# A change to a kernel

A Trainium2 kernel in raw Bass. Each change is traced through the code before it is run; then its result is given, and at the end why.

## The inputs

From the reference program:

~~~python
D_MODEL = 1024
BATCH = 1
SEQ = 1024
DEPTH = 1
D_MIX = D_MODEL
GLA_WIDTH = D_MIX // 2
GLA_HEADS = 4
GLA_DV = GLA_WIDTH // GLA_HEADS
GLA_DK = GLA_DV // 2
GLA_GATE_RANK = 16
GLA_TAU = 16.0
GLA_CHUNK = 16
DIFF_WIDTH = D_MIX - GLA_WIDTH
DIFF_HEADS = 4
DIFF_DV = DIFF_WIDTH // DIFF_HEADS
DIFF_DK = DIFF_DV // 2
Q_BLOCK = 128
REL_BUCKETS = 32
REL_MAX_DIST = 128
N_GROUPS = 4
EXPERTS_PER_GROUP = 8
N_EXPERTS = N_GROUPS * EXPERTS_PER_GROUP
TOP_K = 2
D_EXPERT = 512
ROW_BLOCK = 128
EPS = 1e-6
GLA_QK = GLA_HEADS * GLA_DK
GLA_V = GLA_HEADS * GLA_DV
DIFF_QK = DIFF_HEADS * 2 * DIFF_DK
DIFF_V = DIFF_HEADS * DIFF_DV
SPLIT_SIZES = (GLA_QK, GLA_QK, GLA_V, GLA_V, GLA_GATE_RANK, DIFF_QK, DIFF_QK, DIFF_V)
IN_COLS = 2 * GLA_QK + 2 * GLA_V + GLA_GATE_RANK + 2 * DIFF_QK + DIFF_V
kernel_name = 'hybrid_gla_diffattn_hiermoe'
_drawn_inputs = setup_inputs
def setup_inputs(seed: int = 0) -> dict:
    key = jax.random.key(seed)
    ks = jax.random.split(key, 24)
    f32 = jnp.float32
    def nrm(k, shape, scale):
        return jax.random.normal(k, shape, f32) * scale
    def gain(k, shape):
        return 1.0 + nrm(k, shape, 0.02)
    L = DEPTH
    return {
        'x': nrm(ks[0], (BATCH, SEQ, D_MODEL), 1.0),
        'rel_bias': nrm(ks[1], (REL_BUCKETS, DIFF_HEADS), 0.2),
        'norm1_g': gain(ks[2], (L, D_MODEL)),
        'w_in': nrm(ks[3], (L, D_MODEL, IN_COLS), D_MODEL ** -0.5),
        'gla_wa2': nrm(ks[4], (L, GLA_GATE_RANK, GLA_QK), GLA_GATE_RANK ** -0.5),
        'gla_ba': nrm(ks[5], (L, GLA_QK), 0.01),
        'gla_onorm_g': gain(ks[6], (L, GLA_DV)),
        'diff_qnorm_g': gain(ks[7], (L, DIFF_DK)),
        'diff_knorm_g': gain(ks[8], (L, DIFF_DK)),
        'diff_lq1': nrm(ks[9], (L, DIFF_DK), 0.1),
        'diff_lk1': nrm(ks[10], (L, DIFF_DK), 0.1),
        'diff_lq2': nrm(ks[11], (L, DIFF_DK), 0.1),
        'diff_lk2': nrm(ks[12], (L, DIFF_DK), 0.1),
        'diff_subln_g': gain(ks[13], (L, DIFF_DV)),
        'w_out': nrm(ks[14], (L, D_MIX, D_MODEL), D_MIX ** -0.5),
        'norm2_g': gain(ks[15], (L, D_MODEL)),
        'moe_wg': nrm(ks[16], (L, D_MODEL, N_GROUPS), D_MODEL ** -0.5),
        'moe_bg': nrm(ks[17], (L, N_GROUPS), 0.01),
        'moe_we': nrm(ks[18], (L, D_MODEL, N_EXPERTS), D_MODEL ** -0.5),
        'moe_be': nrm(ks[19], (L, N_EXPERTS), 0.01),
        'moe_w1': nrm(ks[20], (L, N_EXPERTS, D_MODEL, D_EXPERT), D_MODEL ** -0.5),
        'moe_w3': nrm(ks[21], (L, N_EXPERTS, D_MODEL, D_EXPERT), D_MODEL ** -0.5),
        'moe_w2': nrm(ks[22], (L, N_EXPERTS, D_EXPERT, D_MODEL), D_EXPERT ** -0.5),
    }
def setup_inputs(seed=0):
    import zlib
    import numpy as np
    out = dict(_drawn_inputs(seed))
    spreads = {}
    factors = {'gla_ba': 8.0,
     'gla_onorm_g': 10.887,
     'diff_knorm_g': 2.703,
     'diff_lq1': 3.679,
     'diff_lk1': 5.705,
     'diff_subln_g': 8.842,
     'moe_bg': 21.143,
     'moe_be': 13.865,
     'diff_lk2': 5.018,
     'norm2_g': 4.009}
    for name, (base, spread) in spreads.items():
        noise = np.random.default_rng([zlib.crc32(name.encode()), seed]).standard_normal(out[name].shape)
        drawn = base * np.exp(spread * noise) if base else spread * noise
        out[name] = jnp.asarray(drawn.astype(out[name].dtype))
    for name, factor in factors.items():
        out[name] = (out[name] * factor).astype(out[name].dtype)
    return out
~~~

## The kernel

This version passes the check below. Parts that the changes do not touch are left out, as marked.

~~~python
import math
from contextlib import ExitStack
import numpy as np
import concourse.bass as bass
from concourse import mybir
F32 = mybir.dt.float32
F32R = mybir.dt.float32r
BF16 = mybir.dt.bfloat16
U32 = mybir.dt.uint32
I32 = mybir.dt.int32
ALU = mybir.AluOpType
ACT = mybir.ActivationFunctionType
AX = mybir.AxisListType
P = 128
SEQ = 1024
D = 1024
T = SEQ // P
KD = D // P
# ... lines 19 to 32 left out
CAP = 96
MORE = -(-SEQ // CAP) - 1
REL = 3 * P
CW = 256
CHUNKS_E, WC = 6, 2048
# ... lines 38 to 40 left out
def buckets():
# ... lines 42 to 44 left out
    large = exact + (np.log(np.maximum(n, exact).astype(np.float32) / np.float32(exact))
                     / np.float32(math.log(MAX_DIST / exact)) * np.float32(BUCKETS - exact)).astype(np.int32)
    b = np.where(n < exact, n, np.minimum(large, BUCKETS - 1))
# ... lines 48 to 57 stand in the diff
    def sb(name, shape, dt=F32, kib=None):
        size = math.prod(shape[1:]) * mybir.dt.size(dt)
        size = -(-size // 32) * 32
        if kib is None:
            kib = at[0] / 1024
            at[0] += size
        assert kib * 1024 + size <= END * 1024, (name, kib, size)
        return nc.alloc_sbuf_tensor_at(f"{stage}_{name}", shape, dt, offset=int(kib * 1024))
# ... lines 66 to 68 left out
    def sem(name):
        sems.append(nc.alloc_semaphore(f"{stage}_{name}"))
        return sems[-1]
# ... lines 72 to 76 left out
def build(nc, a):
    with ExitStack() as top:
# ... lines 79 to 84 left out
        s = {
            "rel_dram": dram("rel_dram", [HD, REL]), "xn2_dram": dram("xn2_dram", [SEQ, D]),
# ... lines 87 to 102 left out
            "place": place("place", [P, NE, T]), "iota_slot": place("iota_slot", [P, CAP]),
            "counts": place("counts", [1, NE + 1], I32),
            "raw_pair": [[nc.alloc_sbuf_tensor_at(f"w_raw{u}{j}", [P, 2, WC], F32, offset=RAW_PAIRS[u][j] * 1024)
                          for j in range(3)] for u in range(2)],
            "raw_in": [[nc.alloc_semaphore(f"raw_in{u}{c}") for c in range(CHUNKS_E)] for u in range(2)],
        }
        with ExitStack() as c:
            tools = mem(nc, c, "main", top)
            front = stage_front(nc, a, s, tools)
            experts = stage_experts(nc, a, s, tools, front)
            with nc.Block() as block:
                @block.sync
                def _(sp):
                    front["sync"](sp)
                    experts["sync"](sp)
                @block.tensor
                def _(pe):
                    front["tensor"](pe)
# ... lines 121 to 133 left out
        with ExitStack() as c:
            experts["overflow"](mem(nc, c, "overflow", top)[2])
            nc.clear_and_free_semaphores([done for each in s["raw_in"] for done in each])
# ... lines 137 to 147 left out
N = HD * T
# ... lines 149 to 162 left out
def stage_front(nc, a, s, tools):
    sb, ps, sem = tools
# ... lines 165 to 235 left out
    before, ones = sb("before", [P, P], BF16, kib=19.5), sb("ones", [P, P], BF16, kib=19.75)
# ... lines 237 to 243 left out
    top_at, at = sb("top_at", [P, 8], U32, kib=223.6875), sb("at", [P, 2], kib=223.71875)
# ... lines 245 to 247 left out
    raw, wl, wh = s["slot_raw"], s["slot_low"], s["slot_high"]
# ... lines 249 to 268 left out
    w_high, w_low = sem("w_high"), sem("w_low")
# ... lines 270 to 294 left out
    g_scored, kdT_ready, chosen, g_o_mm = sem("g_scored"), sem("kdT_ready"), sem("chosen"), sem("g_o_mm")
    g_taken, state_ready = sem("g_taken"), sem("state_ready")
    g_squared, g_summed, g_rstd = sem("g_squared"), sem("g_summed"), sem("g_rstd")
    gated, g_normed = sem("gated"), sem("g_normed")
    turned_mm, o_high, o_low = sem("turned_mm"), sem("o_high_ready"), sem("o_low_ready")
    hxT_stored, part_done, out_done, added = sem("hxT_stored"), sem("part_done"), sem("out_done"), sem("added")
    h_squared, h_rstd = sem("h_squared"), sem("h_rstd_ready")
    normed = sem("normed")
    xn_out, h_out = [sem("xn_out0"), sem("xn_out1")], [sem("h_out0"), sem("h_out1")]
    logits_mm, logits_ready = sem("logits_mm"), sem("logits_ready")
    r_made, dve_step, pool_step = sem("route_made"), sem("dve_step"), sem("pool_step")
    gmax_ready, top_ready, member_ready = sem("gmax_ready"), sem("top_ready"), sem("member_ready")
# ... lines 307 to 312 stand in the diff
        dve.wait_ge(dve_step, own["dve"])
    def pool_then(pool, ins):
        own["pool"] += 1
        ins.then_inc(pool_step, 1)
        pool.wait_ge(pool_step, own["pool"])
# ... lines 318 to 362 left out
    first = [sum(groups[:n]) for n in range(N + 1)]
    def shares(dve, t):
        V = nc.vector
        dve.wait_ge(exps_ready, t + 1)
        if t >= 1:
            dve.wait_ge(weighed, t)
# ... lines 369 to 375 left out
    def total_counts():
        nc.vector.tensor_copy(counts[:, 0:NE], pc[0:1, :])
        nc.vector.tensor_reduce(counts[:, NE:NE + 1], pc[0:1, :], AX.X, ALU.max)
    def weights_of(pool, t):
# ... lines 380 to 384 left out
        nc.gpsimd.tensor_copy(rows[:, t, :, 5], weight[:]).then_inc(weighed, 1)
    def sync(sp):
# ... lines 387 to 393 left out
        sp.dma_start(g1[:], a["norm1_g"].to_broadcast([P, D])).then_inc(g1_in, 16)
# ... lines 395 to 445 left out
        def load_hx(t):
            if t >= 2:
                sp.wait_ge(h_out[t % 2], 16 * (t // 2))
# ... lines 449 to 466 left out
        sp.dma_start(g2[:], a["norm2_g"].to_broadcast([P, D])).then_inc(g2_in, 16)
        for n in range(1, T + 1):
            t = n - 1
            if RING <= n + 2 < T:
                load_tile(n + 2)
            elif n == RING + 3:
# ... lines 473 to 481 stand in the diff
            sp.dma_start(xn_rows[t], xn[:, t % 2, :]).then_inc(xn_out[t % 2], 16)
            if t + 2 < T:
                load_hx(t + 2)
    def tensor(pe):
# ... lines 486 to 499 left out
        def product(i, k):
# ... lines 501 to 505 left out
            if t == 0 and k % 4 == 0:
                pe.wait_ge(w_low, 2 * ch + k // 4 + 1)
            hi, lo = wh[ch % 2], wl[ch % 2]
# ... lines 509 to 585 left out
        def values(n):
            h, t = item(n)
            pe.wait_ge(wT_ready, first[n + 1])
# ... lines 589 to 594 left out
        def inner(n):
            u = n % 2
            pe.wait_ge(staged, n + 1)
            if n >= 1:
                pe.wait_ge(state_ready, n + 1)
                pe.wait_ge(g_taken, n)
# ... lines 601 to 613 left out
        def outer(n):
            u, i = n % 2, n % RING
            pe.wait_ge(chosen, n + 1)
            pe.wait_ge(state_ready, n + 1)
# ... lines 618 to 630 left out
            last.then_inc(g_o_mm, 1)
        def turn(kind, t, half=0):
            i = turn_of[kind, t, half]
            if kind == "g":
                pe.wait_ge(g_normed, t + 1)
            elif kind == "x":
                pe.wait_ge(added, 2 * t + half + 1)
# ... lines 638 to 642 left out
            elif i == 0:
                pe.wait_ge(wT_ready, first[N])
# ... lines 645 to 655 left out
        def out_products(t, kind):
            pe.wait_ge(o_low, lows_upto(turn_of[kind, t, 0]))
            if kind == "d":
                if t >= 1:
                    pe.wait_ge(added, 2 * t)
                else:
                    pe.wait_ge(exp_done[0], N)
            for half in range(2):
                if t == 0:
                    pe.wait_ge(w_low, 2 * 6 + 2 if half == 0 else 2 * 7 + (1 if kind == "d" else 2))
# ... lines 666 to 686 left out
        def count(t):
            if t == 0:
                pe.wait_ge(r_made, 3)
# ... lines 690 to 729 left out
        for m in range(STEPS):
# ... lines 731 to 746 left out
            for i in transposed_in.get(m, []):
                if m >= 2:
                    pe.wait_ge(wT_ready, first[m - 1])
# ... lines 750 to 772 left out
    def scalar(act):
# ... lines 774 to 778 left out
        def high(t):
            for j in range(2):
                act.wait_ge(transposed, 2 * t + j + 1)
                nc.scalar.copy(xh[:, 4 * j:4 * j + 4, t * P:(t + 1) * P],
                               pt_ahead[(2 * t + j) % 4]).then_inc(x_high, 1)
        def weight_high(ch, h):
# ... lines 785 to 788 left out
            if ch >= 6:
                nc.scalar.activation(dst, src, ACT.Copy, scale=out_gain[:, h:h + 1]).then_inc(w_high, 1)
            else:
                nc.scalar.copy(dst, src).then_inc(w_high, 1)
# ... lines 793 to 825 left out
        def exps(n):
            nk = (item(n)[1] + 1) * P
            for comp in range(2):
                act.wait_ge(max_ready[comp], n + 1)
                if comp == 0 and n >= 2:
                    act.wait_ge(w_transposed, first[n - 1])
# ... lines 832 to 836 left out
        def copies(n):
            if n >= 1:
                act.wait_ge(o_ready, n)
            for g in range(groups[n]):
                w = min(4, item(n)[1] + 1 - 4 * g)
                act.wait_ge(w_transposed, first[n] + g + 1)
                nc.scalar.copy(wT[:, 4 * g:4 * g + w, :], pt[:, 0:w, :]).then_inc(wT_ready, 1)
# ... lines 844 to 851 left out
        def make_factors(n):
            u, i = n % 2, n % RING
            act.wait_ge(arg_ready, n + 1)
            if n >= 2:
                act.wait_ge(state_ready, n)
# ... lines 857 to 863 left out
        def inner(n):
            act.wait_ge(g_scored, n + 1)
            if n >= 1:
                act.wait_ge(g_o_mm, n)
            nc.scalar.copy(kdT[:], gc[:, 0:2 * P].rearrange("p (j x) -> p j x", j=2)).then_inc(kdT_ready, 1)
        def outer(n):
            act.wait_ge(g_o_mm, n + 1)
            if n >= 1:
                act.wait_ge(g_normed, n)
# ... lines 873 to 875 left out
            last.then_inc(g_taken, 1)
            act.wait_ge(g_taken, n + 1)
# ... lines 878 to 880 left out
        def turned_high(kind, t):
# ... lines 882 to 885 left out
            nc.scalar.copy(oh[:, t % 2, k0:k0 + 4, :], tb[i % 2]).then_inc(o_high, 1)
        def store_hxT(t, half):
# ... lines 888 to 891 left out
            nc.scalar.copy(hxT[:, t % 2, 4 * half:4 * half + 4, :], tb[i % 2]).then_inc(hxT_stored, 1)
        def h_square(t, half):
            act.wait_ge(added, 2 * t + half + 1)
            w = slice(512 * half, 512 * half + 512)
            if t >= 1:
                act.wait_ge(h_squared, 2 * t - 1 + half)
            nc.scalar.activation(hsq[:, w], hx[:, t % 2, w], ACT.Square,
                                 accum_out=h_ss[:, half, t:t + 1]).then_inc(h_squared, 1)
# ... lines 900 to 920 left out
        nc.scalar.copy(glr_w[:, :, :, 0, :], glr_raw[:].unsqueeze(2).to_broadcast([P, KD, 4, GR])).then_inc(
            glr_high, 1)
        for i in range(T, AHEAD):
# ... lines 924 to 926 left out
            if name == "glr":
                act.wait_ge(unit_ready, i + 1)
                nc.scalar.copy(glrT[:, t * 512:t * 512 + 512], bank(i)[0:2 * GR, :]).then_inc(free_act, 1)
            elif name == "z":
# ... lines 931 to 935 left out
            elif name in NORMED:
# ... lines 937 to 971 left out
        for n in range(1, T + 1):
# ... lines 973 to 980 left out
            if n < T:
                for half in range(2):
                    h_square(n - 1, half)
# ... lines 984 to 989 stand in the diff
                    store_hxT(n - 1, half)
        route_exps(T - 1)
    def gpsimd(pool):
        def q_root(i):
# ... lines 994 to 997 left out
            pool_then(pool, nc.gpsimd.tensor_scalar(q_rs[:, m % 2, :], q_ss[:, m % 2, :], EPS * DDK, None, ALU.add))
            nc.gpsimd.tensor_tensor(q_rs[:, m % 2, :], q_rs[:, m % 2, :], s["minus_half"][:],
                                    ALU.pow).then_inc(q_rstd, 1)
        def o_root(n):
# ... lines 1002 to 1008 left out
            pool_then(pool, nc.gpsimd.tensor_tensor(o_rs[:, i:i + 1], o_rs[:, i:i + 1], s["minus_half"][:, 0:1],
# ... lines 1010 to 1018 left out
        for t in range(T):
            pool.wait_ge(squared, t + 1)
            pool_then(pool, nc.gpsimd.tensor_scalar(rs[:, t:t + 1], ss[:, t:t + 1], 1.0 / D, EPS, ALU.mult, ALU.add))
# ... lines 1022 to 1047 left out
        def g_root(n):
# ... lines 1049 to 1051 left out
            pool_then(pool, nc.gpsimd.tensor_scalar(g_rs[:], g_ss[:], EPS * GDV, None, ALU.add))
            nc.gpsimd.tensor_tensor(g_rs[:], g_rs[:], s["minus_half"][:, 0:HG], ALU.pow).then_inc(g_rstd, 1)
        def h_root(t):
            pool.wait_ge(h_squared, 2 * t + 2)
            pool_then(pool, nc.gpsimd.tensor_scalar(h_rs[:, t:t + 1], h_ss[:, 0, t:t + 1], h_ss[:, 1, t:t + 1],
# ... lines 1057 to 1062 stand in the diff
                pool.wait_ge(exps_ready, t)
            nc.gpsimd.tensor_scalar(minus_gmax[:], gmax[:], -1.0, None, ALU.mult).then_inc(minus_ready, 1)
            pool.wait_ge(member_ready, t + 1)
            nc.gpsimd.tensor_scalar(rows[:, t, :, 2], member[:, t % 2, :], -float(NONE), float(NONE), ALU.mult,
                                    ALU.add).then_inc(flagged, 1)
        pool.wait_ge(o_squared, N)
        nc.gpsimd.memset(ones[:], 1.0).then_inc(r_made, 1)
        nc.gpsimd.memset(before[:], 1.0).then_inc(r_made, 1)
        pool.wait_ge(r_made, 2)
        nc.gpsimd.affine_select(out=before[:], in_=before[:], compare_op=ALU.is_gt, fill=0.0, base=0,
                                pattern=[[1, P]], channel_multiplier=-1).then_inc(r_made, 1)
        for dst, pattern, base, mult in ((iota_e, [[1, NE]], 0, 0), (iota_t, [[P, T]], 0, 0),
                                         (iota_p, [[0, 1]], 0, 1), (iota_n, [[P, T]], 0, 1),
                                         (order, [[-1, NG]], NG, 0), (s["iota_slot"], [[1, CAP]], 0, 0)):
            nc.gpsimd.iota(dst[:], pattern=pattern, base=base, channel_multiplier=mult,
                           allow_small_or_imprecise_dtypes=True).then_inc(r_made, 1)
        g_root(0)
        pool.wait_ge(r_made, 9)
        nc.gpsimd.tensor_copy(rows[:, :, :, 0], iota_t[:].unsqueeze(2).to_broadcast([P, T, NE])).then_inc(r_made, 1)
        nc.gpsimd.tensor_copy(rows[:, :, :, 1], iota_p[:].unsqueeze(2).to_broadcast([P, T, NE])).then_inc(r_made, 1)
        for n in range(1, T + 1):
            if n >= 2:
                flags(n - 2)
# ... lines 1086 to 1095 stand in the diff
            dve.wait_ge(rstd_ready, t + 1)
            if t >= 2:
                dve.wait_ge(transposed, 2 * (t - 1))
            nc.vector.scalar_tensor_tensor(out=xs[:, t % 2, :], in0=x[:, t % 6, :], scalar=rs[:, t:t + 1],
                                           in1=g1[:], op0=ALU.mult, op1=ALU.mult).then_inc(scaled, 1)
        def low(t):
            for j in range(2):
                n = 2 * t + j
                dve.wait_ge(x_high, n + 1)
                hi = xh[:, 4 * j:4 * j + 4, t * P:(t + 1) * P]
                nc.vector.tensor_tensor(xl[:, 4 * j:4 * j + 4, t * P:(t + 1) * P], pt_ahead[n % 4],
                                        hi.bitcast(F32), ALU.subtract).then_inc(x_low, 1)
        def weight_low(ch, h):
            dve.wait_ge(w_high, 2 * ch + (h if ch < 7 else 1 - h) + 1)
            k = slice(4 * h, 4 * h + 4)
            hi = wh[ch % 2][:, k, :].bitcast(F32)
            if ch >= 6:
                nc.vector.scalar_tensor_tensor(out=wl[ch % 2][:, k, :], in0=raw[ch % 2][:, k, :],
                                               scalar=out_gain[:, h:h + 1], in1=hi, op0=ALU.mult,
                                               op1=ALU.subtract).then_inc(w_low, 1)
            else:
                nc.vector.tensor_tensor(wl[ch % 2][:, k, :], raw[ch % 2][:, k, :], hi,
                                        ALU.subtract).then_inc(w_low, 1)
# ... lines 1119 to 1139 left out
        def lam_part(stage_):
# ... lines 1141 to 1154 left out
            else:
                dve.wait_ge(lam_exp, 1)
                nc.vector.tensor_tensor(lexp[:, 0:1], lexp[:, 1:2], lexp[:, 0:1],
                                        ALU.subtract).then_inc(lam_step, 1)
# ... lines 1159 to 1170 left out
        def weights(n):
# ... lines 1172 to 1207 left out
        def scale_qk(n):
# ... lines 1209 to 1211 left out
            if n >= 2:
                dve.wait_ge(g_o_mm, n - 1)
# ... lines 1214 to 1223 left out
        def mask(n):
            dve.wait_ge(g_scored, n + 1)
            if n >= 1:
                dve.wait_ge(g_o_mm, n)
# ... lines 1228 to 1235 left out
        def carry(n):
            dve.wait_ge(g_o_mm, n + 1)
            for r in (0, 64):
                for p in range(2):
                    last = nc.vector.scalar_tensor_tensor(
                        out=state[r:r + 64, p, :], in0=state[r:r + 64, p, :],
                        scalar=ex[r:r + 64, n % 2, E_B, p, P - 1:P],
                        in1=gc[r:r + 64, p * 256 + 2 * r:p * 256 + 2 * r + P],
                        op0=ALU.mult, op1=ALU.add)
            last.then_inc(state_ready, 1)
# ... lines 1246 to 1248 left out
        def g_norm(n):
# ... lines 1250 to 1255 left out
            nc.vector.tensor_tensor(v, g_o[:].rearrange("p (o h) d -> p o h d", o=2), v,
                                    ALU.mult).then_inc(g_normed, 1)
        def turned_low(kind, t):
            i, k0 = turn_of[kind, t, 0], 0 if kind == "g" else 4
            dve.wait_ge(o_high, lows_upto(i))
            nc.vector.tensor_tensor(ol[:, t % 2, k0:k0 + 4, :], tb[i % 2], oh[:, t % 2, k0:k0 + 4, :].bitcast(F32),
                                    ALU.subtract).then_inc(o_low, 1)
        def add(t, half):
# ... lines 1264 to 1267 left out
            nc.vector.tensor_tensor(h, acc[half], h, ALU.add).then_inc(added, 1)
        def h_norm(t):
            dve.wait_ge(h_rstd, t + 1)
            if t >= 2:
                dve.wait_ge(xn_out[t % 2], 16 * (t // 2))
# ... lines 1273 to 1279 left out
        def route(t):
            V, i = nc.vector, t % 2
            dve.wait_ge(logits_ready, t + 1)
            if t == 0:
                dve.wait_ge(r_made, 9)
# ... lines 1285 to 1301 left out
            if t >= 2:
                dve.wait_ge(counted, t - 1)
                dve.wait_ge(flagged, t - 1)
# ... lines 1305 to 1347 left out
        nc.vector.tensor_tensor(glr_w[:, :, :, 1, :], glr_raw[:].unsqueeze(2).to_broadcast([P, KD, 4, GR]),
                                glr_w[:, :, :, 0, :].bitcast(F32), ALU.subtract).then_inc(glr_low, 1)
# ... lines 1350 to 1352 left out
        nc.vector.tensor_scalar(relf[:, 1:REL], relf[:, 1:REL], relf[:, 0:1], None,
                                ALU.subtract).then_inc(rel_step, 1)
# ... lines 1355 to 1358 left out
        for i in range(T, AHEAD):
# ... lines 1360 to 1372 left out
            if i == INDEX["dk", 3]:
# ... lines 1374 to 1376 left out
                dve_then(dve, nc.vector.tensor_tensor(minz[:], minz[:], absz[:], ALU.subtract))
# ... lines 1378 to 1389 left out
        for m in range(STEPS):
            if 1 <= m < N + 1:
                weights(m - 1)
# ... lines 1393 to 1404 left out
            if m == N - 1:
                exponents(0)
                dve_then(dve, nc.vector.memset(sc[:], 0.0))
                nc.vector.memset(state[:], 0.0).then_inc(state_ready, 1)
# ... lines 1409 to 1416 left out
        carry(0)
# ... lines 1418 to 1420 left out
        dve_then(dve, nc.vector.tensor_scalar(g2[:], g2[:], D ** 0.5, None, ALU.mult))
        dve.wait_ge(router_in, 16 * (4 + KD))
        nc.vector.scalar_tensor_tensor(out=wr[:], in0=wr[:], scalar=D ** 0.5,
                                       in1=g2T[:].unsqueeze(2).to_broadcast([P, KD, NG + NE]), op0=ALU.mult,
                                       op1=ALU.mult).then_inc(prepared, 1)
        for n in range(1, T + 1):
# ... lines 1427 to 1434 left out
            if n == T:
                shares(dve, n - 2)
            add(n - 1, 0)
            add(n - 1, 1)
            if n == T:
                position(n - 2)
# ... lines 1441 to 1449 stand in the diff
                g_norm(n)
                if n >= 2:
                    shares(dve, n - 2)
            logits(n - 1)
        route(T - 1)
# ... lines 1455 to 1464 stand in the diff
def load_chunk(sp, a, s, e, u, c):
    w = expert_weights(a, ("moe_w1", "moe_w2", "moe_w3")[c // 2], e - 1 if c in (2, 3) else e)
    sp.dma_start(s["raw_pair"][u][c // 2][:, c % 2, :], w.rearrange("p (c k) f -> p c (k f)", c=2)[:, c % 2, :]) \
        .then_inc(s["raw_in"][u][c], 16)
def chunks_of(e):
    return (2, 3) if isinstance(e, int) and e == NE else (0, 1, 4, 5) if isinstance(e, int) and e == 0 \
        else range(CHUNKS_E)
def stage_experts(nc, a, s, tools, front):
    sb, ps, sem = tools
    raw, raw_in = s["raw_pair"], s["raw_in"]
    banks, after = front["banks"], front["after"]
    small = [EXPERTS["small"]]
    def at(name, shape, dt=F32):
        return sb(name, shape, dt, kib=EXPERTS[name])
# ... lines 1479 to 1486 stand in the diff
    dest = [tiny(f"dest{u}", [CAP, 1], U32) for u in range(4)]
    wrow = [tiny(f"wrow{u}", [CAP, 1]) for u in range(4)]
# ... lines 1489 to 1495 stand in the diff
    hTh, hTl = at("hT_high", [P, KE, CAP], F32R), at("hT_low", [P, KE, CAP], F32R)
    y = [at(f"y{u}", [CAP, D]) for u in range(2)]
    o_xT_all, o_hT_all = at("o_xT", [P, KD, CAP]), at("o_hT", [P, KE, CAP])
    def four(bank):
        return bank.rearrange("p (j x) -> p j x", j=4)[:, :, 0:CAP]
    pid = banks["pid"][0:CAP, 0:NROUTE]
    px = [four(bank) for bank in banks["px"]]
    ph = [bank[0:CAP] for bank in banks["ph"]]
    pt = four(banks["pt"])
    py = [bank[0:CAP] for bank in banks["py"]]
# ... lines 1506 to 1521 left out
    def pick(q, e, n, u, src=None):
        places = place[:, bass.ds(e, 1), :].rearrange("p a t -> p (a t)") if src is None else src
        nc.vector.tensor_tensor(onehot[u][:], iota[:].unsqueeze(1).to_broadcast([P, T, CAP]),
                                places.unsqueeze(2).to_broadcast([P, T, CAP]),
# ... lines 1526 to 1549 left out
    def gather(pool, q, ids_ready, n, u):
        pool.wait_ge(ids_ready, n + 1)
        pool.sem_inc(q.passed, 1)
        nc.gpsimd.indirect_dma_start(xg[u][:], None, s["xn2_dram"],
                                     bass.IndirectOffsetOnAxis(token[u][:, 0:1], 0),
                                     bounds_check=bound["x"], oob_is_err=False).then_inc(q.xg_in[u], 16)
    def x_transposes(pe, q, n, u, arrived):
        pe.wait_ge(q.xg_in[u], arrived)
        for g in range(2):
            for j in range(4):
                last = nc.tensor.transpose(px[g][:, j, :], xg[u][:].rearrange(
                    "p (c k) -> p k c", k=KD)[:, 4 * g + j, :], ident[0:CAP, 0:CAP])
            last.then_inc(q.x_mm, 1)
    def h_transposes(pe, q, n):
        pe.wait_ge(q.hd, n + 1)
        for j in range(KE):
            last = nc.tensor.transpose(pt[:, j, :], hd[:].rearrange("p (c k) -> p k c", k=KE)[:, j, :],
                                       ident[0:CAP, 0:CAP])
# ... lines 1568 to 1579 left out
        nc.vector.tensor_tensor(hd[:], ph[1][:], sl[:], ALU.mult).then_inc(q.hd, 1)
    def weighted(act, q, g, u, v):
        nc.scalar.activation(y[u][:, g * 512:g * 512 + 512], py[g][:], ACT.Copy,
                             scale=wrow[v][:, 0:1]).then_inc(q.y_ready, 1)
# ... lines 1584 to 1590 stand in the diff
    hT_high, hT_low = sem("hT_high_ready"), sem("hT_low_ready")
    def number(e, c):
        if isinstance(e, int) and e in (0, NE):
            return {0: 0, 1: 1, 4: 2, 5: 3}[c] if e == 0 else CHUNKS_E * NE - 2 + (3, 2).index(c)
# ... lines 1595 to 1610 stand in the diff
        nc.vector.tensor_tensor(wl[slot(c, e)][:], raw[u][c // 2][:, c % 2, :], wh[slot(c, e)][:].bitcast(F32),
                                ALU.subtract).then_inc(w_low, 1)
    def sp_expert(sp, e, r, j, last, tail=False):
# ... lines 1614 to 1620 stand in the diff
        nc.tensor.matmul(out, x_hi, w_hi, start=start, stop=False)
        nc.tensor.matmul(out, x_hi, w_lo, start=False, stop=False)
        return nc.tensor.matmul(out, x_lo, w_hi, start=False, stop=stop)
    def gate(pe, e, c, u):
        pe.wait_ge(w_low, number(e, c) + 1)
        for k in range(KD // 2):
            w = slice(k * DE, (k + 1) * DE)
            kx = KD // 2 * (c % 2) + k
            last = product(ph[c // 4][:], xTh[u][:, kx, :], xTl[u][:, kx, :], wh[slot(c, e)][:, w],
                           wl[slot(c, e)][:, w], kx == 0, kx == KD - 1)
        last.then_inc(chunk_used, 1)
    def down(pe, e, c, first=2):
        pe.wait_ge(w_low, number(e, c) + 1)
        w_hi, w_lo = wh[slot(c, e)], wl[slot(c, e)]
        for k in range(KE // 2):
            kx = KE // 2 * (c % 2) + k
            for g in range(2):
                w = slice(k * D + g * 512, k * D + g * 512 + 512)
                last = product(py[g][:], hTh[:, kx, :], hTl[:, kx, :], w_hi[:, w], w_lo[:, w],
                               c == first and k == 0, c != first and k == KE // 2 - 1)
        last.then_inc(chunk_used, 1)
    def list_tokens(pe, e):
        pe.wait_ge(q.onehot, e + 1)
        if e == 0:
            pe.wait_ge(after["flagged"], T)
            pe.wait_ge(after["r_made"], 10)
            pe.wait_ge(after["g_taken"], T)
# ... lines 1648 to 1653 left out
    def list_weights(pe, e):
        if e == 0:
            pe.wait_ge(after["weighed"], T)
# ... lines 1657 to 1663 left out
    def pe_ids(pe, e, u):
        if some(e, 1):
            pe.wait_ge(q.row_ready, e)
        ids_mm(pe, q, e, e, u)
    def pe_x(pe, e, r, u):
        if some(e, 1):
            pe.wait_ge(xT_low, 2 * e)
        x_transposes(pe, q, e, u, 16 * (r + 1))
    def pe_expert(pe, e, r, j, last, tail=False):
        u = j % 2
        if isinstance(e, int) and e == 0:
# ... lines 1675 to 1697 left out
        if some(e, 2):
            pe.wait_ge(q.y_ready, 2 * e - 2)
        down(pe, e, 3 if tail else 2, first=3 if tail else 2)
        down(pe, e, 2 if tail else 3, first=3 if tail else 2)
# ... lines 1702 to 1705 left out
    def act_expert(act, e, r, j, last, tail=False):
        u = j % 2
        if some(e, 1):
            if not (tail or (isinstance(e, int) and e == 0)):
                high(act, e, r, u, 2)
            act.wait_ge(q.h_mm, e)
            nc.scalar.copy(hTh[:], pt[:]).then_inc(hT_high, 1)
# ... lines 1713 to 1720 stand in the diff
            silu(act, q)
            if some(e, 1):
# ... lines 1723 to 1729 stand in the diff
        if more:
            high(act, e + 1, pair(r, j, 1), 1 - u, 0)
        if some(e, 1):
            act.wait_ge(chunk_used, number(e, 2 if tail else 3) + 1)
            act.wait_ge(q.targets, 2 * e)
            if some(e, 3):
# ... lines 1736 to 1738 left out
        if more:
            high(act, e + 1, pair(r, j, 1), 1 - u, 1)
        if last and j == 3 and not tail:
            high(act, e + 1, pair(r, j, 1), 1 - u, 3)
            high(act, e + 1, pair(r, j, 1), 1 - u, 2)
    def act_x(act, e, u):
        for g in range(2):
            act.wait_ge(q.x_mm, 2 * e + g + 1)
            nc.scalar.copy(xTh[u][:, 4 * g:4 * g + 4, :], px[g][:]).then_inc(xT_high, 1)
    def dve_x(dve, e, u):
        for g in range(2):
            dve.wait_ge(xT_high, 2 * e + g + 1)
            nc.vector.tensor_tensor(xTl[u][:, 4 * g:4 * g + 4, :], px[g][:],
                                    xTh[u][:, 4 * g:4 * g + 4, :].bitcast(F32),
                                    ALU.subtract).then_inc(xT_low, 1)
    def dve_expert(dve, e, r, j, last, tail=False):
        u = j % 2
        if some(e, 1):
            dve.wait_ge(chunk_used, number(e - 1, 5) + 1)
            hidden(dve, q, e - 1)
            if not tail:
                low(dve, e, u, 2)
            dve.wait_ge(hT_high, e)
            nc.vector.tensor_tensor(hTl[:], pt[:], hTh[:].bitcast(F32), ALU.subtract).then_inc(hT_low, 1)
            low(dve, e, u, 2 if tail else 3)
        if tail:
            return
        low(dve, e, u, 4)
        if isinstance(e, int) and e == 0:
# ... lines 1768 to 1776 left out
        elif not (last and j >= 2):
            dve_targets(dve, e + 2, r + 1, (j + 2) % 4)
        if some(e, 1) and not (last and j == 3):
# ... lines 1780 to 1782 left out
        low(dve, e, u, 5)
        if not (last and j == 3):
            low(dve, e + 1, 1 - u, 0)
        if not last:
            pick(q, e + 4, e + 4, u)
        if not (last and j == 3):
            low(dve, e + 1, 1 - u, 1)
        else:
            low(dve, e + 1, 1 - u, 3)
# ... lines 1792 to 1800 left out
    def dve_ids(dve, e, r, j):
        if some(e, 2):
            dve.wait_ge(q.xg_in[j % 2], 16 * r)
        ids(dve, q, e, j % 2, j)
    def dve_targets(dve, e, r, j):
        if some(e, 4):
            dve.wait_ge(q.y_out[j % 2], 16 * (r - 1))
        targets(dve, q, e, j % 2, j)
    def pool_gather(pool, e, u):
        if some(e, 2):
            pool.wait_ge(q.x_mm, 2 * (e - 1))
        gather(pool, q, q.ids, e, u)
    def pool_expert(pool, e, r, j, last, tail=False):
# ... lines 1814 to 1816 left out
        if some(e, 1):
            if some(e, 2):
# ... lines 1819 to 1832 left out
    def sync(sp):
        for u in range(2):
            sp.wait_ge(q.xg_in[u], 16)
        for chunk in (2, 3, 4, 5):
            load_chunk(sp, a, s, 1, 1, chunk)
        over_experts(sp, sp_expert)
# ... lines 1839 to 1861 stand in the diff
        front["weights"](pool, T - 1)
        pool_gather(pool, 2, 0)
        over_experts(pool, pool_expert)
        for u in range(2):
            pool.wait_ge(q.y_out[u], 16 * (NE // 2))
    def vector(dve):
        dve.wait_ge(after["h_squared"], 2 * T)
        for e in range(2):
# ... lines 1870 to 1877 stand in the diff
        over_experts(dve, dve_expert)
    def overflow(sem):
        o = Sems("o", sem, sem("pool_passed"))
# ... lines 1881 to 1885 left out
        def items(eng, item, skip):
            most = eng.value_load(counts[0:1, NE:NE + 1], min_val=0, max_val=SEQ)
            with eng.If(most > CAP):
                with eng.Fori(0, NE) as e:
                    count = eng.value_load(counts[0:1, bass.ds(e, 1)], min_val=0, max_val=SEQ)
                    with eng.Fori(0, MORE) as k:
                        n = MORE * e + k
                        with eng.If(count > CAP * (k + 1)):
# ... lines 1894 to 1903 left out
        def own(eng, n, *counted):
# ... lines 1905 to 1908 left out
        with ExitStack() as b:
            block = b.enter_context(nc.Block())
            @block.sync
            def _(sp):
# ... lines 1913 to 1917 left out
                items(sp, item, lambda eng, n: own(eng, n, *((w_in, 16) for w_in in o_w_in)))
            @block.tensor
            def _(pe):
                def item(pe, e, k, n):
# ... lines 1922 to 1934 left out
                    for g in range(2):
                        for kx in range(KE):
                            last = nc.tensor.matmul(py[g][:], o_hT_all[:, kx, :], raw[0][1][:, kx // 2, :].rearrange(
                                "p (k f) -> p k f", f=D)[:, kx % 2, g * 512:g * 512 + 512],
                                start=(kx == 0), stop=(kx == KE - 1))
                    last.then_inc(o_down, 1)
                items(pe, item, lambda eng, n: own(eng, n, (o.ids_mm, 1), (o.x_mm, 2), (o_gated, 2), (o.h_mm, 1),
                                                   (o_down, 1)))
            @block.scalar
            def _(act):
                def item(act, e, k, n):
                    for g in range(2):
                        act.wait_ge(o.x_mm, 2 * n + g + 1)
                        nc.scalar.copy(o_xT_all[:, 4 * g:4 * g + 4, :], px[g][:]).then_inc(o_xT, 1)
# ... lines 1949 to 1969 left out
            def _(dve):
# ... lines 1971 to 1975 left out
                nc.vector.memset(fresh[0:CAP * (MORE + 1) - SEQ, MORE - 1:MORE], 0.0).then_inc(starts, 1)
                dve.wait_ge(starts, 3)
                def item(dve, e, k, n):
                    dve.wait_ge(turn, n + 1)
                    nc.vector.tensor_tensor(shifted_place[:], place[:, bass.ds(e, 1), :].rearrange(
                        "p a t -> p (a t)"), list_start[:, bass.ds(k, 1)].to_broadcast([P, T]),
                        ALU.subtract).then_inc(shift, 1)
# ... lines 1983 to 2012 left out
~~~

## The check

Each version is built for the chip and then run in the instruction-level simulator with its race detector on. The run must end, and the outputs must be finite and agree with the reference within bounds. A version can fail by a data race, a semaphore race, a deadlock, NaN or inf, wrong values, a read of memory that it has not written, or a refusal by the build. The simulator fills memory that was never written with NaN and refuses most reads of bytes that still belong to an earlier tile.

## Change 1, to the kernel above

~~~diff
--- before.py
+++ after.py
@@ -48,10 +48,10 @@
     return (b[None, :] == np.arange(BUCKETS)[:, None]).astype(np.float32)
 MAP = {"dqT": 20, "dkT": 36, "dv": 52, "slot": 68, "xh": 132, "xl": 164,
        "slot_rows": 196, "place": 199, "iota_slot": 222, "counts": 222.375}
-RAW_PAIRS = ((200, 104, 152), (168, 120, 136))
+RAW_PAIRS = ((200, 104, 68), (168, 120, 136))
 EXPERTS = {"w_high1": 20, "w_high2": 28, "xT_high0": 36, "xT_high1": 39, "xT_low0": 42, "xT_low1": 45, "sl": 48,
            "hd": 50, "hT_high": 52, "hT_low": 53.5, "y0": 55, "o_hT": 59, "o_xT": 60.5, "onehot0": 64, "onehot1": 65.5,
-           "small": 67, "w_low1": 68, "w_low2": 76, "w_high0": 84, "w_low0": 92, "y1": 100, "xg0": 186, "xg1": 190}
+           "small": 67, "w_low1": 152, "w_low2": 160, "w_high3": 104, "w_low3": 112, "w_high0": 84, "w_low0": 92, "y1": 100, "xg0": 186, "xg1": 190}
 END = 223.9
 def mem(nc, c, stage, hold):
     at = [20 * 1024]
@@ -307,6 +307,18 @@
     minus_ready, exps_ready, counted = sem("minus_gmax_ready"), sem("route_exps_ready"), sem("counted")
     placed, shared, weighed, flagged = sem("placed"), sem("shared"), sem("weighed"), sem("flagged")
     own = {"dve": 0, "pool": 0}
+    xg = [sb(f"xg{i}", [CAP, D], kib=EXPERTS[f"xg{i}"]) for i in range(2)]
+    w_first = [[sb(f"w_{part}{i}", [P, WC], F32R, kib=EXPERTS[f"w_{part}{i}"]) for i in (1, 2)]
+               for part in ("high", "low")]
+    w_split_high, w_split_low = sem("w_high_ready"), sem("w_low_ready")
+    def first_high(act, c):
+        act.wait_ge(s["raw_in"][0][c], 16)
+        nc.scalar.copy(w_first[0][c][:], s["raw_pair"][0][0][:, c, :]).then_inc(w_split_high, 1)
+    def first_low(dve, c):
+        dve.wait_ge(w_split_high, c + 1)
+        dve.wait_ge(g_o_mm, T)
+        nc.vector.tensor_tensor(w_first[1][c][:], s["raw_pair"][0][0][:, c, :], w_first[0][c][:].bitcast(F32),
+                                ALU.subtract).then_inc(w_split_low, 1)
     def dve_then(dve, ins):
         own["dve"] += 1
         ins.then_inc(dve_step, 1)
@@ -473,9 +485,12 @@
                 for c in range(2):
                     load_chunk(sp, a, s, 0, 0, c)
             elif n == T:
-                sp.wait_ge(state_ready, T + 1)
-                for e, c in ((0, 4), (0, 5), (1, 0), (1, 1)):
-                    load_chunk(sp, a, s, e, e, c)
+                sp.wait_ge(g_o_mm, T)
+                for c in (0, 1):
+                    load_chunk(sp, a, s, 1, 1, c)
+                sp.wait_ge(added, 2 * T - 1)
+                for c in (4, 5):
+                    load_chunk(sp, a, s, 0, 0, c)
             sp.wait_ge(added, 2 * t + 2)
             sp.dma_start(h_rows[t], hx[:, t % 2, :]).then_inc(h_out[t % 2], 16)
             sp.wait_ge(normed, t + 1)
@@ -984,6 +999,9 @@
                 outer(n)
                 for half in range(2):
                     store_hxT(n - 1, half)
+                if n == T - 1:
+                    for c in range(2):
+                        first_high(act, c)
             else:
                 for half in range(2):
                     h_square(n - 1, half)
@@ -1057,6 +1075,8 @@
                                                     EPS * D, ALU.add, ALU.add))
             nc.gpsimd.tensor_tensor(h_rs[:, t:t + 1], h_rs[:, t:t + 1], s["minus_half"][:, 0:1],
                                     ALU.pow).then_inc(h_rstd, 1)
+        def clear_rows(u):
+            pool_then(pool, nc.gpsimd.memset(xg[u][:], 0.0))
         def flags(t):
             pool.wait_ge(gmax_ready, t + 1)
             if t >= 1:
@@ -1086,10 +1106,16 @@
             if n == T:
                 weights_of(pool, n - 2)
             h_root(n - 1)
+            if n == T - 1:
+                pool.wait_ge(g_o_mm, T)
+                clear_rows(0)
             if n < T:
                 g_root(n)
                 if n >= 2:
                     weights_of(pool, n - 2)
+            if n == T - 1:
+                pool.wait_ge(g_normed, T)
+                clear_rows(1)
         flags(T - 1)
     def vector(dve):
         def scale(t):
@@ -1441,9 +1467,12 @@
             if n < T:
                 if n + 1 < T:
                     scale_qk(n + 1)
-                carry(n)
+                if n + 1 < T:
+                    carry(n)
                 if n >= 2:
                     position(n - 2)
+                if n == T - 1:
+                    first_low(dve, 0)
             h_norm(n - 1)
             if n < T:
                 g_sum(n)
@@ -1455,10 +1484,11 @@
         last_positions()
     banks = {"pid": pm[0][:], "px": [pm[1][:], gc], "ph": [pt[:].rearrange("p j x -> p (j x)"), po[:]], "pt": pl,
              "py": acc}
-    after = {"g_taken": g_taken, "state_ready": state_ready, "g_normed": g_normed, "h_squared": h_squared,
-             "xn_out": xn_out, "h_out": h_out, "flagged": flagged, "weighed": weighed, "r_made": r_made, "pool_step": pool_step}
+    after = {"g_taken": g_taken, "g_normed": g_normed, "h_squared": h_squared,
+             "xn_out": xn_out, "h_out": h_out, "flagged": flagged, "weighed": weighed, "r_made": r_made, "g_o_mm": g_o_mm, "added": added, "pool_step": pool_step}
     return {"sync": sync, "tensor": tensor, "scalar": scalar, "gpsimd": gpsimd, "vector": vector, "banks": banks,
-            "after": after, "shares": shares, "total_counts": total_counts, "weights": weights_of, "pool_then": pool_then, "own": own}
+            "after": after, "shares": shares, "total_counts": total_counts, "weights": weights_of, "first_low": first_low, "own": own,
+            "xg": xg, "w_first": w_first, "w_split": (w_split_high, w_split_low)}
 def expert_weights(a, name, e):
     k = KE if name == "moe_w2" else KD
     return a[name][0][bass.ds(e, 1)].rearrange("a (p k) f -> (a p) k f", k=k)
@@ -1479,8 +1509,9 @@
     def tiny(name, shape, dt=F32):
         small[0] += 1 / 32
         return sb(name, shape, dt, kib=small[0] - 1 / 32)
-    wh = [at(f"w_high{i}", [P, WC], F32R) for i in range(3)]
-    wl = [at(f"w_low{i}", [P, WC], F32R) for i in range(3)]
+    wh, wl = [{i: at(f"w_{part}{i}", [P, WC], F32R) for i in (0, 3)} for part in ("high", "low")]
+    for mine, first in ((wh, front["w_first"][0]), (wl, front["w_first"][1])):
+        mine[1], mine[2] = first
     onehot = [at(f"onehot{u}", [P, T, CAP], BF16) for u in range(2)]
     row = [tiny(f"row{u}", [CAP, NROUTE]) for u in range(4)]
     token = [tiny(f"token{u}", [CAP, 1], U32) for u in range(2)]
@@ -1489,7 +1520,7 @@
     shifted_place = tiny("shifted_place", [P, T])
     list_start = sb("list_start", [P, MORE], kib=67.75)
     fresh = sb("fresh", [CAP, MORE], kib=67.8125)
-    xg = [at(f"xg{u}", [CAP, D]) for u in range(2)]
+    xg = front["xg"]
     xTh = [at(f"xT_high{u}", [P, KD, CAP], F32R) for u in range(2)]
     xTl = [at(f"xT_low{u}", [P, KD, CAP], F32R) for u in range(2)]
     sl, hd = at("sl", [CAP, DE]), at("hd", [CAP, DE])
@@ -1584,7 +1615,7 @@
     def some(n, k):
         return n >= k if isinstance(n, int) else True
     q = Sems("", sem, after["pool_step"])
-    w_high, w_low = sem("w_high_ready"), sem("w_low_ready")
+    w_high, w_low = front["w_split"]
     chunk_used = sem("chunk_used")
     list_mm, listed = sem("list_tokens_mm"), sem("listed")
     xT_high, xT_low = sem("xT_high_ready"), sem("xT_low_ready")
@@ -1595,16 +1626,18 @@
         return CHUNKS_E * e + c - 2
     def slot(c, e=None):
         if isinstance(e, int) and e == 0:
-            return {0: 1, 1: 2, 4: 0, 5: 2}[c]
+            return {0: 1, 1: 2, 4: 0, 5: 3}[c]
         return 2 if isinstance(e, int) and e == NE and c == 2 else (c + 1) % 3
     def high(act, e, r, u, c):
         act.wait_ge(raw_in[u][c], 16 * (r + u) if c in (2, 3) else 16 * (r + 1))
         n = number(e, c)
         if isinstance(e, int) and e == 0:
-            if c == 5:
-                act.wait_ge(chunk_used, 2)
+            if c == 4:
+                act.wait_ge(after["added"], 2 * T - 1)
+            elif c == 5:
+                act.wait_ge(after["added"], 2 * T)
         else:
-            act.wait_ge(chunk_used, n - 1 if isinstance(e, int) and (e, c) == (1, 1) else n - 2)
+            act.wait_ge(chunk_used, n - 3 if isinstance(e, int) and e == 1 and c < 3 else n - 2)
         nc.scalar.copy(wh[slot(c, e)][:], raw[u][c // 2][:, c % 2, :]).then_inc(w_high, 1)
     def low(dve, e, u, c):
         dve.wait_ge(w_high, number(e, c) + 1)
@@ -1614,7 +1647,9 @@
         if not some(e, 2):
             return
         for c in chunks_of(e):
-            if not (isinstance(e, int) and e == 2 and c in (2, 3)):
+            if isinstance(e, int) and e == 2 and c in (2, 3):
+                sp.wait_ge(chunk_used, 4)
+            else:
                 sp.wait_ge(w_low, number(e - 2, c) + 1)
             load_chunk(sp, a, s, e, j % 2, c)
     def product(out, x_hi, x_lo, w_hi, w_lo, start, stop):
@@ -1713,8 +1748,6 @@
             if not tail:
                 high(act, e, r, u, 3)
         if not tail:
-            if isinstance(e, int) and e == 0:
-                high(act, 0, r, u, 4)
             act.wait_ge(chunk_used, number(e, 1) + 1)
             if some(e, 1):
                 act.wait_ge(q.hd, e)
@@ -1723,7 +1756,8 @@
                 high(act, e, r, u, 4)
             if not (last and j == 3):
                 act_x(act, e + 1, 1 - u)
-            high(act, e, r, u, 5)
+            if some(e, 1):
+                high(act, e, r, u, 5)
             more = (0, 1) if not (last and j == 3) else ()
         else:
             more = ()
@@ -1839,23 +1873,19 @@
     def tensor(pe):
         for e in range(2):
             list_tokens(pe, e)
-        pe.wait_ge(after["state_ready"], T + 1)
         pe_x(pe, 0, 0, 0)
         over_experts(pe, pe_expert)
     def scalar(act):
-        for chunk in range(2):
+        for chunk in (4, 5):
             high(act, 0, 0, 0, chunk)
         act_x(act, 0, 0)
         over_experts(act, act_expert)
     def gpsimd(pool):
         set_bounds(pool)
-        pool.wait_ge(after["g_normed"], T)
-        pool.wait_ge(after["state_ready"], T + 1)
-        for u in range(2):
-            front["pool_then"](pool, nc.gpsimd.memset(xg[u][:], 0.0))
         for u in range(2):
             pool.wait_ge(after["xn_out"][u], 16 * (T // 2))
             pool.wait_ge(after["h_out"][u], 16 * (T // 2))
+        front["own"]["gathers"] = front["own"]["pool"]
         for e in range(2):
             pool_gather(pool, e, e)
             front["own"]["pool"] += 1
@@ -1870,8 +1900,8 @@
             pick(q, e, e, e)
         for e in range(2):
             list_token(dve, e)
-        for chunk in range(2):
-            low(dve, 0, 0, chunk)
+        dve.wait_ge(after["pool_step"], front["own"]["gathers"] + 2)
+        front["first_low"](dve, 1)
         dve_x(dve, 0, 0)
         front["shares"](dve, T - 1)
         front["total_counts"]()
~~~

### Trace

1. Hunks in order.
 - Map: `RAW_PAIRS[0][2]` 152→68; `w_low1` 68→152; `w_low2` 76→160; new `w_high3` at 104 and `w_low3` at 112.
 - Front: allocates `xg`, `w_first`, `w_split_*`; adds `first_high` and `first_low`.
 - Sync n==T: expert 1 chunks 0,1 after `g_o_mm` T; expert 0 chunks 4,5 after `added` 2T-1.
 - Scalar n==T-1: two `first_high`.
 - Pool: `clear_rows(0)` after `g_o_mm` T, `clear_rows(1)` after `g_normed` T.
 - Vector: no `carry(T-1)`; `first_low(dve, 0)` at n==T-1.
 - Return dicts: `after` loses `state_ready`, gains `g_o_mm`, `added`; `pool_then` is dropped.
 - Experts: `wh`/`wl` become dicts of four slots; `slot`, `high` and `sp_expert` waits change.
 - Act: chunks 4,5 of expert 0 move ahead of the loop.
 - Tensor and pool lose their `state_ready` waits; vector gains a `pool_step` wait and `first_low(1)`.

2. Expert map in KiB. `raw_pair[0]`: 200-216, 104-120, 68-84. `raw_pair[1]`: 168-184, 120-136, 136-152. `w_high1` 20-28, `w_high2` 28-36, `w_high0` 84-92, `w_low0` 92-100, `y1` 100-104, `w_high3` 104-112, `w_low3` 112-120, `w_low1` 152-160, `w_low2` 160-168, `xg` 186-194. The tinies stay below 68. The only overlap is slot 3 with `raw_pair[0][1]`, chunks 2 and 3 of even experts.

3. Is slot 3 overwritten while in use? It serves only expert 0 chunk 5, number 3. The first load into 104-120 is for e=2, after `sp.wait_ge(chunk_used, 4)`. The fourth `chunk_used` is the gate of chunk 5. That matmul reads both halves, so their writers are finished too. The overlap is closed.

4. Slot reuse. Expert 0: chunks 0,1,4,5 take numbers 0..3 and slots 1,2,0,3. For expert 1:
 - (1,0): n=4, slot 1, last user 0, needs 1; the wait n-3 is 1.
 - (1,1): n=5, slot 2, last user 1, needs 2; wait 2.
 - (1,2): n=6, slot 0, last user 2, needs 3; wait 3.
 - (1,3): n=7, slot 1, last user 4, needs 5; wait n-2 is 5.
 - (1,4): n=8 needs 6, wait 6. (1,5): n=9, slot 0, last user 6, needs 7, wait 7.
 - Tail: (32,3) n=190, slot 1, last user 187, needs 188; wait 188. (32,2) n=191, slot 2, last user 188, needs 189; wait 189.
 Every wait equals what is required. Each `low` waits for its `high`, so `wl` follows.

5. Split counts. Act increments for 0,1 in the front, then chunks 4,5 make 3,4, then `high(1,0)` makes 5. Vector: `first_low(0)`, `first_low(1)`, then `low` 4 and 5 of expert 0, then (1,0). The numbers match on both sides. Reload of raw set 0 for e=2: chunks 0,1 wait `w_low` 1,2; chunks 4,5 wait 3,4. Both readers of each raw half are covered, since the low part waits for the high part.

6. Removing `carry(T-1)`. `state_ready` is now 1 from the memset plus carries 0..T-2, so T. The largest printed waits, in `inner(n)` and `outer(n)`, are n+1 = T. The waits for T+1 are removed in sync, tensor and pool. The last state has no later use, because `outer(T-1)` is the last reader.

7. Does `px[1]`, which is `gc`, lose protection? The dropped `state_ready` T+1 guarded carry's read, and that read is gone. The `kdT` copy reads `gc` before `outer(T-1)` writes it, which needs `kdT_ready`. Earlier carries are awaited by `outer(T-1)`. Tensor writes after tensor writes start and complete in program order, per the Trainium skill's TensorE page. No reader remains.

8. Can `first_low(0)` on Vector deadlock? It waits `w_split_high` 1, from Act after `outer(T-1)` and `store_hxT(T-2)`. Those need `g_o_mm` T, `g_normed` T-1 (the previous Vector round) and transposes that wait `added` up to 2T-2, which the two adds earlier in this round give. `raw_in[0][0]` comes from the load at `n == RING + 3`, issued before the n==T block. `mask(T-1)` sits in unprinted lines; its place before `carry` is required, since old `carry(n)` already waited `g_o_mm` n+1 at the same point. So the new `g_o_mm` T wait is no stricter than the removed one.

9. Pool order. `clear_rows(0)` precedes `g_root(T-1)`. Does `g_o_mm` T need that root? No: the root feeds `g_norm(T-1)`, which follows. `clear_rows(1)` waits `g_normed` T, whose root is already issued. `weights_of(T-3)` lies before that second wait and needs `shared`; Vector's `shares(T-3)` follows `g_norm(T-1)` and waits `weighed` T-3, given by `weights_of(T-4)` a round earlier. The chain advances.

10. Gather after memset: `pool_then` waits for its own completion, so Q7 overlap or the DMA cannot meet an unfinished clear. The two memsets still count in `own["pool"]`, only earlier.

11. `pool_step` wait. `own["gathers"]` is the count before the two `sem_inc`s, so +2 is met only by the second; earlier increments are each awaited by Pool. Gather 1 needs `ids` 2, which both `list_token` calls precede on Vector. The name must be set before Vector is traced. The block's functions after tensor are unprinted; thirteen lines fit scalar, gpsimd, vector in that order.

12. Early DMA destinations. Chunks 4,5 go to 68-84 and `w_high0`/`w_low0` to 84-100 after `added` 2T-1; slot 3 is written after `added` 2T. Output weights live in "slot" from 68. Half 0 reads set 0 and half 1 set 1. If each set holds its high and low together (68-100, 100-132), these waits fit exactly. If all highs come first, 84-100 would still be in use. The layout lines are left out. `y1` and `raw_pair[1][1]` come only after gathers, which follow `h_out` and so `added` 2T.

13. Other early regions: `w_high1`/`w_high2` fall on `dqT` (20-36), and `first_high` writes them only after Act's `outer(T-1)`, which waits `g_o_mm` T. `w_low1`, `w_low2` and 168-184 follow `g_o_mm` T; formerly these bytes waited for the last carry, now absent. Vector's own factor reads come before `first_low`. Whether `g_norm` or an output buffer still reads there is in unprinted allocations. The separate, later wait for `xg1` shows that the bytes were distinguished.

14. Names: `front["pool_then"]` and `after["state_ready"]` have no remaining printed use. Dict indexing suits `wh[slot(...)]`. `w_high_ready` is created once. Sizes of 8 KiB per slot end well under 223.9.

15. Weighing: no printed line shows a race, a stuck wait or a count off by one. The riskiest new access is the chunk 4,5 load and split over the output weights, closed by `sp.wait_ge(added, 2 * T - 1)` and `act.wait_ge(after["added"], 2 * T)` if the slot layout is per set. A data race in an unprinted aliased buffer is the main alternative. The forecast is a pass.

Verdict before the run: it passes the check (chance of passing: 76 in 100).

### Result

The version passed the check.

## Why change 1 passed

A near version deadlocked:

~~~text
DeadlockException: Deadlock detected!
simulate(): machine quiescent with 13 timeline(s) still parked — deadlock:
  Core 0: PL waits for DVE, DVE waits for PL.
  The program has branches, so an instruction said to be still to come may never run.
  Core 0: PL is stuck at I-7372 (TensorCopy, kernel.py:393): main_shared (Sem230) is 7 and must be >= 8. DVE I-9216 (TensorScalarPtr, kernel.py:386) would add 1, but comes 9 instructions after I-9201, where DVE is stuck.
  Core 0: DVE is stuck at I-9201 (EventSemaphore, just before kernel.py:320): main_pool_step (Sem222) is 104 and must be >= 110. PL I-7372 (TensorCopy, kernel.py:393) would add 1, but PL is stuck at it; 25 more inst
~~~

From that version to this one:

~~~diff
--- before.py
+++ after.py
@@ -1886,4 +1886,5 @@
             pool.wait_ge(after["xn_out"][u], 16 * (T // 2))
             pool.wait_ge(after["h_out"][u], 16 * (T // 2))
+        front["own"]["gathers"] = front["own"]["pool"]
         for e in range(2):
             pool_gather(pool, e, e)
@@ -1900,5 +1901,5 @@
         for e in range(2):
             list_token(dve, e)
-        dve.wait_ge(after["pool_step"], front["own"]["pool"] + 2)
+        dve.wait_ge(after["pool_step"], front["own"]["gathers"] + 2)
         front["first_low"](dve, 1)
         dve_x(dve, 0, 0)
~~~

The riskiest line is the new Vector wait `dve.wait_ge(after["pool_step"], front["own"]["gathers"] + 2)`. It stands ahead of `front["first_low"](dve, 1)` and so ahead of `front["shares"](dve, T - 1)`.

Pool runs `front["weights"](pool, T - 1)` right after the first two gathers, and that waits for `shared` at T, which is 8. So Vector may ask only for increments that Pool makes before `weights`. `gathers` is saved before the two `pool_gather` calls, each of which adds 1 by `pool.sem_inc(q.passed, 1)`. The target therefore ends at the second one.

The near version read `front["own"]["pool"]` when Vector was emitted, after Pool's whole program had raised the counter. The message shows the result. Vector needs 110 while the semaphore stands at 104. Pool's TensorCopy needs `main_shared` 8 and has 7, and that missing increment lies behind Vector's wait. Likely 104 is exactly `gathers + 2`. Of the six above it, two are then the `+ 2`, which counts the gathers a second time, and four come from `weights`; the helper's lines are left out.

The rule comes from the code and the message: a counter read at emission must be the value at the awaited point. Pool also waits for `xn_out` and `h_out` before the two increments, so Vector's wait likely also orders the write of `w_low2` after those stores; no run of a version without it is shown.

On a chip. No chip run of this version is shown, and a pass in the simulator leaves that open.

The trace in hindsight. The forecast was right. Step 11 decided it: it took the saved count as the value before the two increments, with the second one meeting the wait. It did not set the wait against `shares(T - 1)` behind it on Vector and `weights` on Pool, the cycle that the near run met. Step 11 rested on a guess at the emission order, and the near message supports it: 110 exceeds what Pool reached. Steps 8, 12 and 13 rested on left-out lines for the place of `mask`, the weight layout and the early aliases. The pass settles those doubts for the simulator only.

To carry over. When a wait on one engine takes its target from a Python counter that another engine's emission raises, check the counter's value at the awaited instruction, and check that none of the counted increments needs work queued behind that wait.
